# A change to a kernel

A Trainium2 kernel in raw Bass. Each change is traced through the code before it is run; then its result is given, and at the end why.

## The inputs

From the reference program:

~~~python
D_MODEL = 1024
BATCH = 1
SEQ = 512
DEPTH = 1
CHUNK = 64
N_META = 16
D_MIX = D_MODEL
HEAD_DIM = 64
LRU_WIDTH = D_MIX // 4
LRU_HEADS = LRU_WIDTH // HEAD_DIM
CONV_A = 4
LRU_C = 8.0
FOX_WIDTH = D_MIX // 2
FOX_HEADS = FOX_WIDTH // HEAD_DIM
Q_BLOCK = 128
RWKV_WIDTH = D_MIX - LRU_WIDTH - FOX_WIDTH
RWKV_HEADS = RWKV_WIDTH // HEAD_DIM
W_RANK = 64
A_RANK = 64
G_RANK = 128
V_RANK = 32
GN_EPS = 64e-5
A_COLS = 2 * LRU_WIDTH
B_COLS = 3 * FOX_WIDTH + FOX_HEADS
C_COLS = 3 * RWKV_WIDTH + W_RANK + A_RANK + G_RANK
D_IN = A_COLS + B_COLS + C_COLS
C_SPLITS = (RWKV_WIDTH, 2 * RWKV_WIDTH, 3 * RWKV_WIDTH, 3 * RWKV_WIDTH + W_RANK, 3 * RWKV_WIDTH + W_RANK + A_RANK)
D_FF = 2816
CONV_F = 3
EPS = 1e-6
DEPTH_2 = 2
GRID_W = 64
CTX_LEN = 256
A_Q_HEADS = 8
A_KV_HEADS = 2
A_GROUP = A_Q_HEADS // A_KV_HEADS
A_WINDOW = 128
A_BLOCK = 128
B_HEADS = 4
NA_ROWS = 8
NA_COLS = 16
C_CHANNELS = 256
C_CONV_WIDTH = 31
A_Q_W = A_Q_HEADS * HEAD_DIM
A_KV_W = A_KV_HEADS * HEAD_DIM
def setup_inputs(seed=0):
    out = dict(first_inputs(seed))
    for name, value in second_inputs(seed + 1).items():
        if name != "x":
            out[name + "_2"] = value
    return out
def setup_inputs(seed=0):
    import zlib
    import numpy as np
    out = dict(_drawn_inputs(seed))
    spreads = {}
    factors = {'lru_gate_a_b': 29.652,
     'lru_gate_x_b': 8.0,
     'rwkv_w_up': 8.0,
     'rwkv_ln_b': 5.088,
     'ctx_2': 7.267,
     'c_ctx_2': 2.995,
     'b_mod_2': 8.0,
     'a_sink_2': 42.024,
     'nat_bias_2': 64.0,
     'conv_b_2': 8.0,
     'conv_ln_g_2': 22.104,
     'conv_ln_b_2': 53.144}
    for name, (base, spread) in spreads.items():
        noise = np.random.default_rng([zlib.crc32(name.encode()), seed]).standard_normal(out[name].shape)
        drawn = base * np.exp(spread * noise) if base else spread * noise
        out[name] = jnp.asarray(drawn.astype(out[name].dtype))
    for name, factor in factors.items():
        out[name] = (out[name] * factor).astype(out[name].dtype)
    return out
~~~

## The kernel

This version passes the check below. Parts that the changes do not touch are left out, as marked.

~~~python
import collections
from contextlib import ExitStack
import numpy as np
import concourse.bass as bass
from concourse import mybir
F32 = mybir.dt.float32
ALU = mybir.AluOpType
ACT = mybir.ActivationFunctionType
AX = mybir.AxisListType
P = 128
D = 1024
KD = D // P
SEQ = 512
N_META = 16
T1 = SEQ + N_META
HALF1 = T1 // 2
HD = 64
BANK = 512
NEG = -1e30
LRU_W = 256
FOX_W = 512
FOX_HEADS = FOX_W // HD
# ... lines 23 to 27 left out
NCH = T1 // CH
CPT = P // CH
EXP_HALF = float(np.exp(-0.5))
GN_EPS = 64e-5
RMS_EPS = 1e-6
CTX = 256
T2 = SEQ + CTX
NT2 = T2 // P
NTL = SEQ // P
LAYERS = 2
# ... lines 38 to 40 left out
N_EXP = 16
CAP_L = 2 * SEQ // N_EXP
CAP_C = 2 * CTX // N_EXP
# ... lines 44 to 50 left out
BIAS_ROWS = 2 * GRID_H - 1
BIAS_PAD = 128
RING = 8
LENT = (3, 7)
CHUNK = 2048
def constants():
    p = np.arange(P)
    f = np.float32
    parts = {}
    parts["ident"] = np.eye(P)
# ... lines 61 to 66 stand in the diff
    upper_in = same & (p[:, None] <= p[None, :])
    lower = same & (p[:, None] > p[None, :])
    parts["mask_u"] = np.concatenate([-1.0 * upper, 1.0 * upper], 1)
    parts["mask_o"] = np.concatenate([-1.0 * upper_in, 1.0 * upper_in], 1)
    parts["mask_l"] = -1.0 * lower
    parts["chunk_of"] = (p[:, None] // CH == np.arange(CPT)[None, :])
    parts["eye_head"] = (p[:, None] % HD == np.arange(HD)[None, :])
    parts["scan_keep"] = np.broadcast_to(np.arange(T1) % CH != 0, (P, T1))
    first_only = len(parts)
    parts["iota"] = np.broadcast_to(np.arange(CAP_L), (P, CAP_L))
    parts["token"] = p[:, None] + P * np.arange(NT2)[None, :]
    parts["low_half"] = (p[:, None] % HD) // CAP_C
    parts["band"] = np.concatenate([np.where(p[None, :] >= p[:, None], 0, -NEG), np.zeros((P, P + CTX)),
# ... lines 80 to 105 left out
        at, n = {}, 0
# ... lines 107 to 122 left out
    at, n = {}, 0
    for name in names:
        at[name] = n
# ... lines 126 to 137 left out
        self.sem, self.base = sem, 0
    def of(self, n):
        return self.base + n
    def close(self, n):
        self.base += n
class Steps:
    def __init__(self, eng, sem):
        self.eng, self.sem, self.n = eng, sem, 0
# ... lines 146 to 148 left out
    def free(self, ins):
        ins.then_inc(self.sem, 1)
        self.n += 1
# ... lines 152 to 156 left out
class Stream:
# ... lines 158 to 164 left out
        self.ahead, self.loads = [], None
        self.freed_by = {}
        self.before, self.turn = [], []
# ... lines 168 to 187 left out
    def issue(self, sp):
        for dst, src in self.ahead:
            sp.dma_start(dst, src).then_inc(self.loads, 16)
# ... lines 191 to 206 left out
    out, at = [], 0
# ... lines 208 to 220 left out
        def _(pe):
            for i, g in enumerate(groups):
                for n in g.get("needs", ()):
                    k.stream.wait(pe, n)
                if "after" in g:
                    pe.wait_ge(*g["after"])
                if i >= places:
                    before = i - places
                    free = free_v if before % 2 == 0 else free_s
                    pe.wait_ge(free.sem, free.of(turn(before)))
                for out, lhsT, rhs, start, stop in g.get("mm", ()):
                    mm = pe.matmul(out, lhsT, rhs, start=start, stop=stop, skip_group_check=True)
                for out, src, n in g.get("tr", ()):
                    mm = pe.transpose(out, src, k.c("ident")[0:n, 0:n])
                mm.then_inc(ready.sem, 1)
                for n in g.get("last", ()):
                    k.stream.freed(n, ready.sem, ready.of(i + 1))
        @block.vector
        def _(dve):
            steps = k.steps(dve, "v")
            if beside:
                beside[0](dve, steps)
            for i in range(0, len(groups), 2):
                dve.wait_ge(ready.sem, ready.of(i + 1))
                finish(steps, free_v.sem, evacuate(k, "v", i, steps))
            dve.wait_ge(free_v.sem, free_v.of((len(groups) + 1) // 2))
        @block.scalar
        def _(act):
            steps = k.steps(act, "s")
            if beside:
                beside[1](act, steps)
            for i in range(1, len(groups), 2):
                act.wait_ge(ready.sem, ready.of(i + 1))
                finish(steps, free_s.sem, evacuate(k, "s", i, steps))
            if len(groups) > 1:
                act.wait_ge(free_s.sem, free_s.of(len(groups) // 2))
        @block.sync
        def _(sp):
            k.stream.issue(sp)
# ... lines 260 to 269 left out
def copy_out(k, who, out, src, scale=None, bias=None):
    nc = k.nc
    if who == "v":
# ... lines 273 to 276 left out
        if scale is None:
            return nc.vector.tensor_scalar(out, src, bias, None, ALU.add)
        return nc.vector.tensor_scalar(out, src, scale, bias, ALU.mult, ALU.add)
# ... lines 280 to 282 left out
    if bias is not None:
        kw["bias"] = bias
    return nc.scalar.activation(out, src, ACT.Identity, **kw)
def load(k, pairs):
    loads = k.sig["load"]
    with k.nc.Block() as block:
        @block.sync
        def _(sp):
            for dst, src in pairs:
                sp.dma_start(dst, src).then_inc(loads.sem, 16)
# ... lines 293 to 305 stand in the diff
        for c in range(0, KD, 4):
            bank = len(groups) % 8
            groups.append(dict(places=8, tr=[(k.ps[0:P, bank, j * P:j * P + n], src[:, (c + j) * P:(c + j + 1) * P], n)
                                             for j in range(4)]))
            todo.append((bank, c, n, at, which))
    def take(k, who, i, steps):
        bank, c, n, at, which = todo[i]
        return [copy_out(k, who, dst[:, c + j, at:at + n], k.ps[:, bank, j * P:j * P + n],
                         scale(which, c + j), bias(which, c + j) if bias else None) for j in range(4)]
# ... lines 315 to 339 left out
        l, at = batch // 2, n * (batch % 2)
        dst = k.mod[:, l, at:at + n, :].rearrange("p (j b) w -> p j b w", b=2)
        src = bank[:, 2 * P:2 * P + 64].rearrange("p (b j w) -> p j b w", b=2, w=2)[:, 0:self.BATCH]
        add = k.b_mod[:, l, at:at + n].rearrange("p (j b) -> p j b", b=2).unsqueeze(3).to_broadcast([P, self.BATCH, 2, 2])
        return dve.tensor_tensor(dst, src, add, ALU.add)
PROB = 2 * T2
def attention(k, pairs, prob, before=None):
# ... lines 347 to 350 left out
    N = len(pairs)
    NB = len(prob)
    with ExitStack() as ctx:
        sb = k.alloc(ctx)
# ... lines 355 to 358 left out
        S = [k.psf[:, 2 * BANK * h:2 * BANK * (h + 1)] for h in range(2)]
# ... lines 360 to 364 left out
        with nc.Block() as block:
# ... lines 366 to 464 left out
            def _(act):
# ... lines 466 to 487 left out
                act.wait_ge(pt_ready.sem, pt_ready.of(N))
            @block.sync
            def _(sp):
                k.stream.issue(sp)
# ... lines 492 to 497 left out
def rms_scale(k, jobs):
    nc = k.nc
    squared, rooted, meant = k.sig["squared"], k.sig["rooted"], k.sig["meant"]
    with ExitStack() as ctx:
        sb = k.alloc(ctx)
        junk = sb("junk", [P, 2, D])
        ssq = sb("ssq", [P, 8])
        root = sb("root", [P, 8])
        with nc.Block() as block:
            @block.scalar
            def _(act):
                def root_of(i):
                    n = jobs[i][2]
                    act.wait_ge(meant.sem, meant.of(i + 1))
                    act.activation(root[0:n, i:i + 1], ssq[0:n, i:i + 1], ACT.Sqrt).then_inc(rooted.sem, 1)
                for i, (x, out, n, gain, res) in enumerate(jobs):
                    if i >= 2:
                        act.wait_ge(squared.sem, squared.of(i - 1))
                    act.activation(junk[0:n, i % 2, :], x, ACT.Square,
                                   accum_out=ssq[0:n, i:i + 1]).then_inc(squared.sem, 1)
                    if i >= 1:
                        root_of(i - 1)
                root_of(len(jobs) - 1)
            @block.vector
            def _(dve):
                steps = k.steps(dve, "v")
                def scale(i):
                    x, out, n, gain, res = jobs[i]
                    dve.wait_ge(rooted.sem, rooted.of(i + 1))
                    steps(dve.reciprocal(root[0:n, i:i + 1], root[0:n, i:i + 1]))
                    if gain is None:
                        steps.free(dve.tensor_scalar(out, x, root[0:n, i:i + 1], None, ALU.mult))
                    else:
                        steps(dve.scalar_tensor_tensor(out, x, root[0:n, i:i + 1], gain, ALU.mult, ALU.mult))
                        steps.free(dve.tensor_tensor(res, out, res, ALU.add))
                for i, (x, out, n, gain, res) in enumerate(jobs):
                    dve.wait_ge(squared.sem, squared.of(i + 1))
                    dve.tensor_scalar(ssq[0:n, i:i + 1], ssq[0:n, i:i + 1], 1.0 / D, RMS_EPS, ALU.mult,
                                      ALU.add).then_inc(meant.sem, 1)
                    if i >= 1:
                        scale(i - 1)
                scale(len(jobs) - 1)
                steps.join()
            @block.sync
            def _(sp):
                k.stream.issue(sp)
    for s in (squared, rooted, meant):
        s.close(len(jobs))
def halves(ap):
    return ap.rearrange("p (h t) -> p h t", h=2)
def first_block(k):
    nc = k.nc
    stream, c1 = k.stream, k.c1
    with ExitStack() as outer:
        hT = k.hT
        with ExitStack() as ctx:
            sb = k.alloc(ctx)
            OT = sb("OT", [P, 2, T1])
            mixed = sb("mixed", [P, 9, 2, T1])
            xt = k.h1
            flat = xt[:, :, :].rearrange("p t d -> p (t d)")
            forget = flat[0:FOX_HEADS, NT2 * D - T1:NT2 * D]
# ... lines 560 to 585 stand in the diff
        sb = k.alloc(ctx)
        Wend = sb("Wend", [P, 2, NCH])
        with ExitStack() as inner:
            mixer_inputs(k, k.alloc(inner), hT, OT, G, bonusT, kap, bet, kti, rho, bend, kend, vv, Wend, forget)
# ... lines 590 to 596 stand in the diff
def places_of_tokens():
    return [(0, N_META)] + [(N_META + P * j, P) for j in range(NTL)]
def mixer_inputs(k, sb, hT, OT, G, bonusT, kap, bet, kti, rho, bend, kend, vv, Wend, forget):
    nc, c1, c, stream = k.nc, k.c1, k.c, k.stream
    ps = k.ps
    sg_ = k.sig
    ready, taken = sg_["product"], sg_["taken_s"]
    shifted, activated, summed, read_s, read_v = (sg_[n] for n in ("tokens_shifted", "low", "made", "moved", "taken_v"))
    decays, exps, squares, crossed = (sg_[n] for n in ("fine", "fin2", "meant", "meant2"))
    conved, forgot, logged, scaled, tanhed, doubled, rooted, mixed = (sg_[n] for n in (
        "conved", "forgot", "logged", "scaled", "tanhed", "doubled", "rooted", "lru_done"))
    spilled = k.spilled
    pc = sb("pc", [P, 8, T1 + 1])
    t1 = sb("t1", [P, 6, T1])
    cum = sb("cum", [P, 2, T1])[:, :, :]
    logs = sb("logs", [FOX_HEADS, 2, T1])
    stage = sb("stage", [P, STAGES, T1])
# ... lines 614 to 617 left out
    flat = k.h1[:, :, :].rearrange("p t d -> p (t d)")
    PAD = 3
    ya, u, rg, ig = (flat[:, 2 * T1 * i:2 * T1 * (i + 1)].rearrange("p (g t) -> p g t", g=2) for i in range(4))
    at = 8 * T1
# ... lines 622 to 640 left out
    with nc.Block() as block:
        @block.tensor
        def _(pe):
            def project(i):
# ... lines 645 to 650 left out
                if kind == "v":
                    at, m = tokens[j]
                    s = stream.slot(n).rearrange("p (k c) -> p k c", k=KD)
                    for c_ in range(KD):
                        mm = pe.matmul(ps[0:m, bank, 0:256], hT[:, c_, at:at + m], s[:, c_, :], start=c_ == 0, stop=c_ == KD - 1,
                                       skip_group_check=True)
# ... lines 657 to 666 left out
            def product(j, lhsT, rhs):
# ... lines 668 to 674 left out
                for h in range(2):
                    mm = pe.matmul(ps[:, bank + h, 0:HALF1], lhsT, rhs[:, h * HALF1:(h + 1) * HALF1], start=True, stop=True,
                                   skip_group_check=True)
# ... lines 678 to 705 left out
        def _(act):
            steps = k.steps(act, "s")
            def evacuate(i):
# ... lines 709 to 720 left out
                else:
                    m = i - FIRST_STORE
                    if m >= STAGES:
                        s = spilled[m % STAGES]
                        act.wait_ge(s.sem, s.of(16 * (m // STAGES)))
# ... lines 726 to 732 left out
            def read(j, out, func, **kw):
                act.wait_ge(summed.sem, summed.of(j + 1))
                act.activation(halves(out), small(j), func, **kw).then_inc(read_s.sem, 1)
# ... lines 736 to 738 left out
            for i in range(len(jobs)):
# ... lines 740 to 757 left out
                elif i == 5:
                    act.wait_ge(decays.sem, decays.of(3))
                    act.activation(kap, sg, ACT.Exp, scale=-EXP_HALF).then_inc(exps.sem, 1)
                    act.activation(kend, bend, ACT.Exp, scale=-EXP_HALF).then_inc(exps.sem, 1)
# ... lines 762 to 780 left out
                elif i == 20:
                    act.wait_ge(doubled.sem, doubled.of(1))
                    act.activation(w, w, ACT.Sqrt).then_inc(rooted.sem, 1)
            act.wait_ge(rooted.sem, rooted.of(1))
            act.wait_ge(taken.sem, taken.of(len(jobs)))
        @block.vector
        def _(dve):
# ... lines 788 to 861 left out
            for g in range(2):
                dve.wait_ge(summed.sem, summed.of(8 + g + 1))
                dve.tensor_tensor(halves(bonusT[:, g, :]), small(8 + g), halves(vv[:, g, :]), ALU.mult).then_inc(read_v.sem, 1)
# ... lines 865 to 880 left out
            dve.wait_ge(rooted.sem, rooted.of(1))
# ... lines 882 to 886 left out
            dve.tensor_tensor(ig, w, ya, ALU.mult).then_inc(mixed.sem, 1)
            dve.wait_ge(mixed.sem, mixed.of(1))
        @block.gpsimd
        def _(pool):
            def store(m):
                i = FIRST_STORE + m
                n, j, kind, x = jobs[i]
                pool.wait_ge(taken.sem, taken.of(i + 1))
                if kind == "v":
                    t, at = tokens[j][1], SPILL_V + j * FOX_W + 256 * x
                    y = pool.dma_start(k.spill[0:t, at:at + 256], stage[0:t, m % STAGES, 0:256])
                else:
                    at = (SPILL_Q if kind == "q" else SPILL_K) + x * T1
                    y = pool.dma_start(k.spill[:, at:at + T1], stage[:, m % STAGES, :])
                y.then_inc(spilled[m % STAGES].sem, 16)
            for m in range(STORES):
# ... lines 903 to 908 stand in the diff
    for s in (ready, taken):
# ... lines 910 to 916 stand in the diff
    read_s.close(12)
    decays.close(3)
# ... lines 919 to 925 stand in the diff
    NT = NTL + 1
    ns = [P] * NTL + [N_META]
    m = k.h1[:, :, :].rearrange("p a c -> p (a c)")[:, 0:5 * H * P].rearrange("p (a h t) -> p a h t", a=5, h=H)
    q = sb("pw", [P, 3, H, P])
    tkn = sb("tok", [P, 4, RW])
    w = sb("tk", [P, 3, RW])
# ... lines 932 to 939 left out
    made, moved, lifted, widened = (k.sig[n] for n in ("made", "moved", "lifted", "widened"))
    chained, stepped, written = (k.sig[n] for n in ("chained", "stepped", "out_taken"))
    multiplied, collected = k.sig["multiplied"], k.sig["collected"]
    MADE, CHAIN, OUT, MOD = 0, 4, 6, 7
    def steps_of(t):
        n, it = ns[t], t % 2
# ... lines 946 to 958 left out
        def grams(kinds):
            def pe2(pe):
                for a, (l, r) in enumerate(kinds):
                    for p in range(2):
                        for g in range(2):
                            col = ((a % 2) * 2 + g) * P
                            mm = pe.matmul(ps[0:n, 2 * (a // 2) + p, col:col + n], hp(l, g, p), hp(r, g, p), start=True, stop=True,
                                           skip_group_check=True)
# ... lines 967 to 981 left out
        def mm4(bank, lhs, rhs):
            def f(pe):
                for h in range(H):
                    mm = pe.matmul(ps[0:n, bank, h * P:h * P + n], lhs[0:n, h, 0:n], rhs[0:n, h, 0:n], start=True, stop=True,
                                   skip_group_check=True)
# ... lines 987 to 1062 left out
    S = len(lists[0])
    at = lambda t, s: S * t + s + 1
# ... lines 1065 to 1074 left out
    copied, folded = k.sig["copied"], k.sig["folded"]
    with nc.Block() as block:
        @block.tensor
        def _(pe):
            def stage(t, s):
                if s >= 1:
                    pe.wait_ge(moved.sem, moved.of(at(t, s - 1)))
                    pe.wait_ge(lifted.sem, lifted.of(at_act(t, s - 1)))
                elif t >= 1:
                    pe.wait_ge(moved.sem, moved.of(at(t - 1, S - 1)))
                    pe.wait_ge(lifted.sem, lifted.of(at_act(t - 1, S - 1)))
# ... lines 1086 to 1088 left out
            def link(i):
# ... lines 1090 to 1092 left out
                if ch == 0:
                    pe.wait_ge(moved.sem, moved.of(at(t, S - 1)))
                    pe.wait_ge(lifted.sem, lifted.of(at_act(t, S - 1)))
# ... lines 1096 to 1110 left out
                if i + 1 in (CPT * (t + 1), NCH):
                    mm.then_inc(k.sig["out"].sem, 1)
            for n, (t, s, i) in enumerate(slots):
# ... lines 1114 to 1118 left out
                if batch < BATCHES and j < BATCH:
                    chunk = BATCH * batch + j
                    if chunk == 0:
                        pe.wait_ge(copied.sem, copied.of(1))
                    elif j == 0:
                        pe.wait_ge(collected.sem, collected.of(batch))
                    modulation.multiply(pe, chunk, ps[:, MOD, :]).then_inc(multiplied.sem, 1)
                    k.stream.freed(modulation.chunks[chunk], multiplied.sem, multiplied.of(chunk + 1))
                elif batch < BATCHES:
                    pe.wait_ge(copied.sem, copied.of(batch + 2))
                    modulation.fold(pe, rows, ps[:, MOD, :]).then_inc(folded.sem, 1)
        @block.vector
        def _(dve):
# ... lines 1132 to 1136 left out
            for n, (t, s, i) in enumerate(slots):
                if t is not None:
# ... lines 1139 to 1141 left out
                    steps.tell(moved.sem)
                if i is not None:
# ... lines 1144 to 1148 left out
                    if i + 1 in (CPT * (u + 1), NCH):
                        m_ = ns[u]
                        dve.wait_ge(k.sig["out"].sem, k.sig["out"].of(u + 1))
# ... lines 1152 to 1154 left out
                if batch < BATCHES and j == BATCH:
                    dve.wait_ge(folded.sem, folded.of(batch + 1))
                    modulation.collect(dve, batch, ps[:, MOD, :]).then_inc(collected.sem, 1)
            dve.wait_ge(written.sem, written.of(NT))
            dve.wait_ge(collected.sem, collected.of(BATCHES))
        @block.scalar
        def _(act):
            steps = k.steps(act, "s")
            def expand(t):
                n = ns[t]
                if t >= 1:
                    act.wait_ge(made.sem, made.of(at(t - 1, S - 1)))
                act.wait_ge(moved.sem, moved.of(at(t, 0)))
# ... lines 1168 to 1173 left out
            steps.tell(copied.sem)
            for n, (t, s, i) in enumerate(slots):
# ... lines 1176 to 1181 left out
                if batch < BATCHES and j == BATCH - 1:
# ... lines 1183 to 1185 left out
                    act.copy(rows[:, :], ps[:, MOD, 0:2 * P]).then_inc(copied.sem, 1)
                if t is not None and s == 0:
                    expand(t)
            act.wait_ge(copied.sem, copied.of(BATCHES + 1))
        @block.sync
        def _(sp):
# ... lines 1192 to 1197 stand in the diff
    widened.close(NT)
    chained.close(NCH - 1)
    stepped.close(NCH)
    for x in (written, k.sig["out"]):
        x.close(NT)
    multiplied.close(BATCH * BATCHES)
# ... lines 1204 to 1280 stand in the diff
    steps(dve.reciprocal(w, w))
    steps(dve.tensor_tensor(tmp, tmp, w, ALU.mult))
    steps(dve.tensor_tensor(lnw, lnw, tmp, ALU.add))
def forgetting(k, qT, kT, v, decay, mixT):
    c = k.c
    place = places_of_tokens()
    def forbid(t):
        at, n = place[t]
        def work(dve, steps):
            x = decay[0:n, :, at:at + n]
            steps(dve.tensor_tensor(x, x, c("causal")[0:n, 0:n].unsqueeze(1).to_broadcast([n, FOX_HEADS, n]), ALU.add))
# ... lines 1292 to 1294 left out
        at, n = place[t]
# ... lines 1296 to 1306 left out
        sb = k.alloc(ctx)
        attention(k, pairs, [sb("prob", [P, PROB])[:, :] for _ in range(3)])
def mix_out(k, sb, mixT, OT, hT):
    nc, c, c1, ps, psf, stream = k.nc, k.c, k.c1, k.ps, k.psf, k.stream
# ... lines 1311 to 1321 left out
    eps = sb("eps", [P, 1])
    made, copied, taken, rooted, summed = (k.sig[n] for n in ("made", "low", "taken_v", "rooted", "added"))
    rescaled, normed, turned, moved_v, moved_s = (k.sig[n] for n in ("fine", "normed", "turned", "moved", "taken_s"))
    loads = k.sig["load"]
# ... lines 1326 to 1334 left out
    with nc.Block() as block:
        @block.tensor
        def _(pe):
# ... lines 1338 to 1360 left out
            for half in range(2):
                for c_ in range(KD):
                    q = 32 * (c_ % 4)
                    mm = pe.matmul(ps[q:q + 32, 6 + half, :], lhs(c_, 0, 32), weights(half, c_), start=c_ < 4, stop=c_ >= 4,
                                   skip_group_check=True)
            mm.then_inc(made.sem, 1)
            pe.wait_ge(copied.sem, copied.of(1))
            for half in range(2):
                mm = pe.matmul(ps[0:SEEN, 4 + half, :], c("fold")[:, N_META - SEEN:N_META], part[:, half, :], start=True, stop=True,
                               skip_group_check=True)
# ... lines 1371 to 1383 left out
        def _(act):
            steps = k.steps(act, "s")
            def root(which, e, src):
# ... lines 1387 to 1389 left out
                act.activation(q, q, ACT.Sqrt, scale=1.0 / D, bias=eps[0:n, :]).then_inc(rooted.sem, 1)
# ... lines 1391 to 1410 left out
            steps.tell(copied.sem)
# ... lines 1412 to 1456 left out
        def _(sp):
            stream.issue(sp)
# ... lines 1459 to 1471 left out
def feed_down(k, sb, actT):
    nc, c, ps, psf, stream = k.nc, k.c, k.ps, k.psf, k.stream
# ... lines 1474 to 1480 left out
    eps = sb("eps", [P, 2])
# ... lines 1482 to 1485 left out
    ready, done, taken, rooted, meant, rooted2 = (k.sig[n] for n in ("product", "made", "taken_v", "rooted", "meant2", "rooted2"))
    shifted, normed, turned, moved_v, moved_s = (k.sig[n] for n in ("shifted", "normed", "turned", "moved", "taken_s"))
    loads = k.sig["load"]
# ... lines 1489 to 1495 left out
    with nc.Block() as block:
        @block.tensor
        def _(pe):
# ... lines 1499 to 1518 left out
            def moved(n):
# ... lines 1520 to 1547 left out
        def _(act):
            steps = k.steps(act, "s")
            def root(j):
# ... lines 1551 to 1554 left out
            def norm(t):
# ... lines 1556 to 1558 left out
                act.activation(u[:, t, :], y[:, t, :], ACT.Identity, scale=rstd[:, t:t + 1],
                               bias=shift[:, t:t + 1]).then_inc(normed.sem, 1)
# ... lines 1561 to 1636 left out
        def _(sp):
            stream.issue(sp)
# ... lines 1639 to 1644 left out
def feed_up(k, sb, hT, actT):
# ... lines 1646 to 1651 left out
    ready, copied, conved, gelued, mixed = (k.sig[x] for x in ("product", "taken_s", "fine", "low", "taken_v"))
    with nc.Block() as block:
        @block.tensor
        def _(pe):
            for j in range(FT):
                n = k.stream.take()
                k.stream.wait(pe, n)
                if j >= 2:
                    pe.wait_ge(copied.sem, copied.of(j - 1))
                for gv in range(2):
                    w = column_chunk(k, n, gv)
                    for c_ in range(KD):
                        for h in range(2):
                            mm = pe.matmul(k.ps[:, 4 * (j % 2) + 2 * gv + h, 0:HALF], w(c_),
                                           hT[:, c_, FIRST + h * HALF:FIRST + (h + 1) * HALF], start=c_ == 0, stop=c_ == KD - 1,
                                           skip_group_check=True)
                mm.then_inc(ready.sem, 1)
                k.stream.freed(n, ready.sem, ready.of(j + 1))
        @block.scalar
        def _(act):
            steps = k.steps(act, "s")
            def gelu(j):
                act.wait_ge(conved.sem, conved.of(j + 1))
                g = conv[:, j % 2, 0, :]
                act.activation(g, g, ACT.Gelu_apprx_tanh).then_inc(gelued.sem, 1)
            for j in range(FT):
                act.wait_ge(ready.sem, ready.of(j + 1))
                if j >= 2:
                    act.wait_ge(conved.sem, conved.of(j - 1))
                for gv in range(2):
                    b = 4 * (j % 2) + 2 * gv
                    steps.free(act.copy(halves(raw[:, j % 2, gv, :]), k.ps[:, b:b + 2, 0:HALF]))
                steps.tell(copied.sem)
                if j >= 1:
                    gelu(j - 1)
            gelu(FT - 1)
            act.wait_ge(gelued.sem, gelued.of(FT))
# ... lines 1689 to 1715 left out
        def _(sp):
            k.stream.issue(sp)
# ... lines 1718 to 1723 left out
        sb = k.alloc(ctx)
        const2, cols2 = k.const2, k.cols2
        at = {n: (const2, v) for n, v in CONSTS[2][1].items()}
        first, k.at = k.c, at
# ... lines 1728 to 1741 left out
    ready, taken, meant, rooted = sg["product"], sg["taken_v"], sg["meant"], sg["rooted"]
    meant2, rooted2, normed, made, moved = sg["meant2"], sg["rooted2"], sg["normed"], sg["made"], sg["moved"]
# ... lines 1744 to 1753 left out
        sb = k.alloc(ctx)
# ... lines 1755 to 1869 left out
                def _(pool):
                    for t in range(nt):
                        pool.wait_ge(normed.sem, normed.of(t + 1))
                        pool.dma_start(keep[P * t:P * t + P, :], u[:, t, :]).then_inc(sg["kept"].sem, 16)
            @block.sync
            def _(sp):
                k.stream.issue(sp)
                if store is not None:
                    for t in range(nt):
                        sp.wait_ge(normed.sem, normed.of(t + 1))
                        sp.dma_start(store(t), x[:, t, :]).then_inc(stored.sem, 16)
                    sp.wait_ge(stored.sem, stored.of(16 * nt))
# ... lines 1882 to 1897 left out
    ready, totalled, meant, rooted, normed, stored, loads = (sg[n] for n in ("product", "squared", "meant", "rooted", "normed", "stored", "load"))
    with ExitStack() as ctx:
        sb = k.alloc(ctx)
        mean = sb("mean", [P, nt])
        rstd = sb("rstd", [P, nt])
        eps = sb("eps", [P, 1])
# ... lines 1904 to 1906 left out
            def _(pe):
                for t in range(nt):
                    for half in range(2):
                        bank = k.ps[:, 2 * t + half, :]
                        pe.matmul(bank, k.c("ident"), total[:, t, half * BANK:(half + 1) * BANK], start=True, stop=False,
                                  skip_group_check=True)
                        mm = placed(pe, t, half, bank)
                    mm.then_inc(ready.sem, 1)
            @block.scalar
            def _(act):
                steps = k.steps(act, "s")
                steps(act.activation(eps[:, :], k.one, ACT.Identity, scale=LN_EPS))
                for t in range(nt + 1):
                    if t < nt:
                        act.wait_ge(ready.sem, ready.of(t + 1))
                        act.activation(x[:, t, :], sum_of(t), ACT.Identity, accum_out=mean[:, t:t + 1]).then_inc(totalled.sem, 1)
                    if t >= 1:
                        r = rstd[:, t - 1:t]
                        act.wait_ge(meant.sem, meant.of(t))
                        steps(act.activation(x[:, t - 1, :], sum_of(t - 1), ACT.Square, bias=mean[:, t - 1:t], accum_out=r))
                        act.activation(r, r, ACT.Sqrt, scale=1.0 / D, bias=eps[:, :]).then_inc(rooted.sem, 1)
            @block.vector
            def _(dve):
                steps = k.steps(dve, "v")
                dve.wait_ge(loads.sem, loads.of(32))
                for t in range(nt + 1):
                    if t < nt:
                        m = mean[:, t:t + 1]
                        dve.wait_ge(totalled.sem, totalled.of(t + 1))
                        dve.tensor_scalar(m, m, -1.0 / D, None, ALU.mult).then_inc(meant.sem, 1)
                    if t >= 1:
                        s = t - 1
                        r, y = rstd[:, s:s + 1], x[:, s, :]
                        dve.wait_ge(rooted.sem, rooted.of(s + 1))
                        steps(dve.reciprocal(r, r))
                        steps(dve.scalar_tensor_tensor(y, sum_of(s), mean[:, s:s + 1], gb[:, 0, :], ALU.add, ALU.mult))
                        dve.scalar_tensor_tensor(y, y, r, gb[:, 1, :], ALU.mult, ALU.add).then_inc(normed.sem, 1)
                dve.wait_ge(normed.sem, normed.of(nt))
            @block.sync
            def _(sp):
                k.stream.issue(sp)
                for t in range(nt):
                    sp.wait_ge(normed.sem, normed.of(t + 1))
                    sp.dma_start(k.out[0, P * t:P * t + P, :], x[:, t, :]).then_inc(stored.sem, 16)
                sp.wait_ge(stored.sem, stored.of(16 * nt))
# ... lines 1952 to 1956 left out
    made, moved, loads = k.sig["made"], k.sig["moved"], k.sig["load"]
# ... lines 1958 to 1963 left out
        def _(sp):
            for i in range(2):
                sp.dma_start(gb[:, i, :], k.dram["rows2"][l, i].partition_broadcast(P)).then_inc(loads.sem, 16)
            k.stream.issue(sp)
            sp.wait_ge(loads.sem, loads.of(32))
        @block.vector
        def _(dve):
            steps = k.steps(dve, "v")
            for i, (w, c_) in enumerate(todo):
                if i >= 2:
                    dve.wait_ge(made.sem, made.of(i - 1))
                gate = mod[:, 2 * KD + c_:2 * KD + c_ + 4, w:w + 1].to_broadcast([P, 4, P])
                dve.tensor_tensor(diag[:, i % 2, :, :], c("ident").unsqueeze(1).to_broadcast([P, 4, P]), gate,
                                  ALU.mult).then_inc(moved.sem, 1)
            for i, (w, c_) in enumerate(todo):
                dve.wait_ge(made.sem, made.of(i + 1))
                steps.free(dve.tensor_copy(grow[:, w, c_ * P:(c_ + 4) * P], k.ps[:, i, :]))
            steps.join()
        @block.tensor
        def _(pe):
            for i in range(len(todo)):
                pe.wait_ge(moved.sem, moved.of(i + 1))
                pe.matmul(k.ps[:, i, :], c("ones"), diag[:, i % 2, :, :].rearrange("p a q -> p (a q)"), start=True,
                          stop=True).then_inc(made.sem, 1)
# ... lines 1988 to 1991 left out
def layer(k, l, x, mod, a, b):
# ... lines 1993 to 1998 left out
    with ExitStack() as outer:
        z = k.alloc(outer)("z", [P, 2, conv_width(nq)])
        with ExitStack() as inner:
# ... lines 2002 to 2011 left out
            NB = 4
# ... lines 2013 to 2060 left out
    ps, psf = k.ps, k.psf
    ready, taken, loads = k.sig["product"], k.sig["taken_s"], k.sig["load"]
# ... lines 2063 to 2072 left out
    scale = -HD ** -0.5
# ... lines 2074 to 2238 left out
        def _(sp):
            stream.issue(sp)
# ... lines 2241 to 2251 left out
    for half in range(2):
# ... lines 2253 to 2318 left out
def experts(k, sb, l, x, mod, ntq, moe, u, uT):
    nc, c, c2 = k.nc, k.c, k.c2
    ps, psf = k.ps, k.psf
    stream = k.stream
    PAIRS = N_EXP // 2
    C = int(ntq > NTL)
    PARTS = 1 + C
    G = C
# ... lines 2327 to 2371 left out
    with nc.Block() as block:
        @block.tensor
        def _(pe):
# ... lines 2375 to 2458 left out
            def scatter(n):
                for i in range(N_SC):
# ... lines 2461 to 2463 left out
                    pe.matmul(ps[:, MISC + half, :], gtL[:, n % 2, t, :], yeL[:, half * BANK:(half + 1) * BANK], start=True, stop=True,
                              skip_group_check=True).then_inc(scat.sem, 1)
# ... lines 2466 to 2674 left out
        def _(sp):
            stream.issue(sp)
# ... lines 2677 to 2692 left out
    def placed(pe, t, half, bank):
        if t < NTL:
            return pe.matmul(bank, gtL[:, gate_place(LAST), t, :], yeL[:, half * BANK:(half + 1) * BANK], start=False, stop=True,
                             skip_group_check=True)
        return pe.matmul(bank, gtC[:, t - NTL, half, :], yeC[:, :], start=False, stop=True, skip_group_check=True)
    return placed
def route(k, sb, spare, uT, aff, pos, ntq, x, mod, moe, growL, growC):
    nc, c, c2 = k.nc, k.c, k.c2
    made, moved, low = k.sig["made"], k.sig["moved"], k.sig["low"]
    ps = k.ps
    nx = sb("nx", [P, NT2])
    affT, work, one = (x[0:N_EXP, 0:T2] for x in spare[0:3])
# ... lines 2705 to 2713 left out
    parts = [(0, SEQ, CAP_L)] + ([(SEQ, CTX, CAP_C)] if ntq > NTL else [])
    r = c2("router", 0, KD * 32).rearrange("p (k e) -> p k e", k=KD)
    halved, part = k.sig["halved"], spare[4]
    half = ntq * P // 2
    with nc.Block() as block:
        @block.tensor
        def _(pe):
# ... lines 2721 to 2731 left out
            for i in range(len(row_jobs)):
                pe.wait_ge(row_diag.sem, row_diag.of(i + 1))
                out = row_of(i)[1]
                pe.matmul(out, c("ones")[:, 0:out.shape[0]], diag[:, i % 2, :, :].rearrange("p a q -> p (a q)"), start=True,
                          stop=True, skip_group_check=True).then_inc(row_made.sem, 1)
            pe.wait_ge(moved.sem, moved.of(1))
# ... lines 2738 to 2740 left out
            pe.wait_ge(moved.sem, moved.of(2))
# ... lines 2742 to 2746 left out
        def _(act):
            steps = k.steps(act, "s")
            for i, (w, h) in enumerate(row_jobs):
                if i == 1:
                    act.wait_ge(made.sem, made.of(1))
                    act.copy(part[:, 0:half], ps[:, 0, 0:half]).then_inc(halved.sem, 1)
# ... lines 2753 to 2774 left out
        def _(dve):
# ... lines 2776 to 2789 left out
            steps.tell(moved.sem)
# ... lines 2791 to 2803 left out
            dve.sem_inc(moved.sem, 1)
# ... lines 2805 to 2807 left out
        def _(sp):
            k.stream.issue(sp)
# ... lines 2810 to 2815 left out
SIGNALS = ["product", "taken_v", "taken_s", "load", "squared", "rooted", "meant", "meant2", "rooted2", "shifted", "normed", "scores", "row_max", "exp", "probs",
# ... lines 2817 to 2821 left out
    at = RING + sum(LENT[:l])
# ... lines 2823 to 2828 left out
        for l, at in enumerate(moe_at):
# ... lines 2830 to 2837 left out
    out, at = [], 0
# ... lines 2839 to 2842 left out
def program(nc, dram, out):
    k = Kernel()
    k.nc, k.dram, k.out = nc, dram, out
    with ExitStack() as ctx:
        k.ctx = ctx
        k.uid = 0
        def alloc(scope):
            def sb(name, shape, dt=F32):
                k.uid += 1
                return scope.enter_context(nc.sbuf_tensor(f"{name}_{k.uid}", shape, dt))
            return sb
        k.alloc = alloc
        sb = alloc(ctx)
        k.ps = ctx.enter_context(nc.psum_tensor("ps", [P, 8, BANK], F32))
        k.psf = k.ps[:, :, :].rearrange("p b c -> p (b c)")
        k.sig = {n: Signal(ctx.enter_context(nc.semaphore(n))) for n in SIGNALS}
        done = {w: Steps(None, ctx.enter_context(nc.semaphore("steps_" + w))) for w in ("v", "s", "g")}
        def steps(eng, who):
            done[who].eng = eng
            return done[who]
        k.steps = steps
# ... lines 2864 to 2870 left out
            chunks += w2[l * LAYER_CHUNKS:(l + 1) * LAYER_CHUNKS]
            k.moe_at.append(len(chunks))
            chunks += [dram["w_exp"][l, pair, j] for pair in range(N_EXP // 2) for j in range(PAIR_CHUNKS)]
        slots = slot_order(len(chunks), k.whole_ring, k.moe_at)
        k.stream = Stream(ring, loaded, chunks, slots)
        k.stream.limit = k.whole_ring
# ... lines 2877 to 2882 stand in the diff
        k.b_mod = sb("b_mod", [P, LAYERS, 6 * KD])
        k.mod = sb("mod", [P, LAYERS, 6 * KD, 2])
        const = sb("const", [P, CONSTS[0][0].shape[1]])
        k.h1 = sb("h1", [P, NT2, D])
        n_cond, n_const1, n_const2 = KD * Modulation.WIDE, CONSTS[1][0].shape[1], CONSTS[2][0].shape[1]
        cond, const1, cols1, hT = parts_of(n_cond, n_const1, NP1, KD * T1)
        const2, cols2, tokens = parts_of(n_const2, LAYERS * NP2, NT2 * D)
        both = sb("both", [P, max(hT.stop, tokens.stop)])
        k.cond = both[:, cond].rearrange("p (k c) -> p k c", k=KD)
        const1, cols1 = both[:, const1], both[:, cols1]
        k.hT = both[:, hT].rearrange("p (k t) -> p k t", k=KD)
        k.const2, k.cols2 = both[:, const2], both[:, cols2].rearrange("p (l c) -> p l c", l=LAYERS)
        k.tokens_a = both[:, tokens]
        at = {**{n: (const, x) for n, x in CONSTS[0][1].items()}, **{n: (const1, x) for n, x in CONSTS[1][1].items()}}
# ... lines 2897 to 2899 left out
        k.one = const[:, CONSTS[0][1]["ones"][0]:CONSTS[0][1]["ones"][0] + 1]
# ... lines 2901 to 2927 left out
def lay_out(i):
# ... lines 2929 to 2972 left out
    bias = np.zeros((LAYERS, 4, BIAS_ROWS + 1, BIAS_PAD), f)
# ... lines 2974 to 2992 left out
~~~

## The check

Each version is built for the chip and then run in the instruction-level simulator with its race detector on. The run must end, and the outputs must be finite and agree with the reference within bounds. A version can fail by a data race, a semaphore race, a deadlock, NaN or inf, wrong values, a read of memory that it has not written, or a refusal by the build. The simulator fills memory that was never written with NaN and refuses most reads of bytes that still belong to an earlier tile.

## Change 1, to the kernel above

~~~diff
--- before.py
+++ after.py
@@ -61,6 +61,7 @@
     parts["ones"] = np.ones((P, P))
     parts["fold"] = p[:, None] % 32 == np.arange(32)[None, :]
     parts["head_ones"] = (p[:, None] // HD == p[None, :] // HD)
+    parts["head_mean"] = (p[:, None] % 32 // 16 == p[None, :] // HD) / 16
     parts["causal"] = np.where(p[None, :] <= p[:, None], 0, -NEG)
     same = p[:, None] // CH == p[None, :] // CH
     upper = same & (p[:, None] < p[None, :])
@@ -293,13 +294,6 @@
             k.stream.issue(sp)
             sp.wait_ge(loads.sem, loads.of(16 * len(pairs)))
     loads.close(16 * len(pairs))
-def arrive(k, n):
-    loads = k.sig["load"]
-    with k.nc.Block() as block:
-        @block.sync
-        def _(sp):
-            sp.wait_ge(loads.sem, loads.of(16 * n))
-    loads.close(16 * n)
 def to_channels(k, tiles, dst, scale, bias=None):
     groups, todo = [], []
     for src, n, at, which in tiles:
@@ -560,26 +554,25 @@
             rms_scale(k, [(xt[0:N_META, NTL, :], xt[0:N_META, NTL, :], N_META, None, None)] +
                       [(xt[:, j, :], xt[:, j, :], P, None, None) for j in range(NTL)])
             to_channels(k, token_tiles(xt, xt[0:N_META, NTL, :]), hT, lambda w, c: c1("norm_mix_pre", c))
-            delta_rule(k, hT, OT, mixed, forget)
+            decay = flat[:, 0:FOX_HEADS * T1].rearrange("p (h t) -> p h t", h=FOX_HEADS)
+            delta_rule(k, hT, OT, mixed, forget, flat[:, 0:FOX_HEADS * T1])
             k.stream.limit = len(k.stream.chunks)
             mixT = mixed[:, 0:3, :, :].rearrange("p a g t -> p (a g) t")
             v = mixed[:, 3:6, :, :].rearrange("p a g t -> p (a g t)")[:, 0:5 * FOX_W].rearrange("p (t c) -> p t c", t=5)
-            decay = flat[:, 0:FOX_HEADS * T1].rearrange("p (h t) -> p h t", h=FOX_HEADS)
             at = SPILL_K + 3 * T1
             k.stream.ahead = [(hT[:, KD - 1, :], k.spill[:, at:at + T1]),
                               (mixT[:, 0:2, :].rearrange("p g t -> p (g t)"), k.spill[:, 0:2 * T1]),
                               (v[0:N_META, 0, :], k.spill[0:N_META, SPILL_V:SPILL_V + FOX_W]),
                               (v[:, 1:5, :].rearrange("p t c -> p (t c)"), k.spill[:, SPILL_V + FOX_W:SPILL_V + 5 * FOX_W])]
             with ExitStack() as scope:
-                group_norm(k, k.alloc(scope), OT, mixed[:, 8], mixed[:, 7], forget, decay)
-            arrive(k, 5)
+                group_norm(k, k.alloc(scope), OT, mixed[:, 8], mixed[:, 7])
             forgetting(k, hT[:, 0:4, :], hT[:, 4:8, :], v, decay, mixT)
             mix_out(k, sb, mixT, OT, hT)
         feed_forward(k, hT)
 def column_chunk(k, n, j):
     s = k.stream.slot(n).rearrange("p (k c) -> p k c", k=KD)
     return lambda c: s[:, c, j * P:(j + 1) * P]
-def delta_rule(k, hT, OT, mixed, forget):
+def delta_rule(k, hT, OT, mixed, forget, decay):
     nc = k.nc
     kap, bet, kti, rho, bend, kend, vv, G, bonusT = (mixed[:, i] for i in range(9))
     with ExitStack() as ctx:
@@ -590,7 +583,7 @@
         k.stream.ahead = [(hT[:, 0:KD - 1, :].rearrange("p k t -> p (k t)"), k.spill[:, SPILL_Q:SPILL_K + 3 * T1])]
         modulation = Modulation(k)
         with ExitStack() as scope:
-            delta_tiles(k, k.alloc(scope), OT, kap, bet, kti, rho, bend, kend, vv, Wend, modulation)
+            delta_tiles(k, k.alloc(scope), OT, kap, bet, kti, rho, bend, kend, vv, Wend, modulation, decay)
 SPILL_Q, SPILL_K, SPILL_V = 2 * T1, 6 * T1, 10 * T1
 N_SPILL = SPILL_V + 5 * FOX_W
 STAGES = 4
@@ -903,6 +896,7 @@
                 store(m)
             pool.wait_ge(mixed.sem, mixed.of(1))
             pool.dma_start(k.spill[:, 0:2 * T1], flat[:, 6 * T1:8 * T1]).then_inc(spilled[STAGES].sem, 16)
+            pool.dma_start(k.forget_rows.rearrange("(h t) -> h t", h=FOX_HEADS), forget).then_inc(spilled[STAGES].sem, 16)
         @block.sync
         def _(sp):
             stream.issue(sp)
@@ -910,7 +904,7 @@
         s.close(len(jobs))
     for s in range(STAGES):
         spilled[s].close(16 * len(range(s, STORES, STAGES)))
-    spilled[STAGES].close(16)
+    spilled[STAGES].close(32)
     for s in (shifted, activated, read_v, logged, tanhed):
         s.close(2)
     summed.close(14)
@@ -919,7 +913,7 @@
     exps.close(4)
     for s in (squares, crossed, conved, forgot, scaled, doubled, rooted, mixed):
         s.close(1)
-def delta_tiles(k, sb, OT, kap, bet, kti, rho, bend, kend, vv, Wend, modulation):
+def delta_tiles(k, sb, OT, kap, bet, kti, rho, bend, kend, vv, Wend, modulation, decay):
     nc, c = k.nc, k.c
     ps = k.ps
     H = RW_HEADS
@@ -1192,6 +1186,8 @@
             for x in k.spilled:
                 sp.wait_ge(x.sem, x.of(0))
             k.stream.issue(sp)
+            sp.wait_ge(made.sem, made.of(at(NT - 1, S - 2)))
+            sp.dma_start(decay, k.forget_rows.partition_broadcast(P)).then_inc(k.sig["load"].sem, 16)
     for x in (made, moved):
         x.close(S * NT)
     lifted.close(len(shared))
@@ -1204,77 +1200,71 @@
     copied.close(BATCHES + 1)
     for x in (folded, collected):
         x.close(BATCHES)
-def group_norm(k, sb, OT, bonusT, G, forget, decay):
+def group_norm(k, sb, OT, bonusT, G):
     nc, c, c1, ps = k.nc, k.c, k.c1, k.ps
     sq = sb("sq", [P, 2, T1])
-    eps = sb("eps", [P, 1])
-    made, moved, spread, copied, rooted = (k.sig[n] for n in ("made", "moved", "product", "taken_s", "rooted"))
-    N = 2 * FOX_HEADS
-    def sums(g):
+    eps = sb("eps", [P, 2])
+    root = sb("root", [P, HALF1])
+    made, moved, rooted, turned_over, spread, loads = (k.sig[n] for n in ("made", "moved", "rooted", "fine", "product", "load"))
+    SUMS = 4
+    def spread_sums(g):
         return ps[:, 2 * g:2 * g + 2, 0:HALF1]
     with nc.Block() as block:
         @block.tensor
         def _(pe):
-            def head_sums(src, g):
+            for g in range(2):
                 for h in range(2):
-                    mm = pe.matmul(ps[:, 2 * g + h, 0:HALF1], c("head_ones"), src[:, g, h * HALF1:(h + 1) * HALF1], start=True,
+                    mm = pe.matmul(ps[:, 2 * g + h, 0:HALF1], c("head_ones"), OT[:, g, h * HALF1:(h + 1) * HALF1], start=True,
                                    stop=True, skip_group_check=True)
                 mm.then_inc(made.sem, 1)
-            def broadcast(i):
-                h, half = i // 2, i % 2
-                if i >= 4:
-                    pe.wait_ge(copied.sem, copied.of(i - 3))
-                sel = c("ident")[0:FOX_HEADS, h:h + 1].to_broadcast([FOX_HEADS, P])
-                pe.matmul(ps[:, 4 + i % 4, 0:HALF1], sel, forget[:, half * HALF1:(half + 1) * HALF1], start=True,
-                          stop=True).then_inc(spread.sem, 1)
-            for g in range(2):
-                head_sums(OT, g)
-            for i in range(4):
-                broadcast(i)
             for g in range(2):
                 pe.wait_ge(moved.sem, moved.of(g + 1))
-                head_sums(sq, g)
-            for i in range(4, N):
-                broadcast(i)
+                for h in range(2):
+                    b = 32 * (2 * g + h)
+                    mm = pe.matmul(ps[b:b + 32, SUMS, 0:HALF1], c("head_ones")[:, 0:P:4], sq[:, g, h * HALF1:(h + 1) * HALF1],
+                                   start=True, stop=True, skip_group_check=True)
+            mm.then_inc(made.sem, 1)
+            pe.wait_ge(turned_over.sem, turned_over.of(1))
+            for g in range(2):
+                for h in range(2):
+                    b = slice(32 * (2 * g + h), 32 * (2 * g + h) + 32)
+                    mm = pe.matmul(ps[:, 2 * g + h, 0:HALF1], c("head_mean")[b, :], root[b, :], start=True, stop=True,
+                                   skip_group_check=True)
+                mm.then_inc(spread.sem, 1)
         @block.scalar
         def _(act):
-            def copy(i):
-                h, half = i // 2, i % 2
-                act.wait_ge(spread.sem, spread.of(i + 1))
-                act.copy(decay[:, h, half * HALF1:(half + 1) * HALF1], ps[:, 4 + i % 4, 0:HALF1]).then_inc(copied.sem, 1)
-            for i in range(4):
-                copy(i)
+            steps = k.steps(act, "s")
+            steps(act.activation(eps[:, 1:2], k.one, ACT.Sqrt))
             act.wait_ge(moved.sem, moved.of(2))
-            for g in range(2):
-                act.wait_ge(made.sem, made.of(3 + g))
-                act.activation(halves(sq[:, g, :]), sums(g), ACT.Sqrt, scale=1.0 / HD, bias=eps[:, :]).then_inc(rooted.sem, 1)
-            for i in range(4, N):
-                copy(i)
-            act.wait_ge(copied.sem, copied.of(N))
+            act.wait_ge(made.sem, made.of(3))
+            act.activation(root[:, :], ps[:, SUMS, 0:HALF1], ACT.Sqrt, scale=1.0 / HD, bias=eps[:, 0:1]).then_inc(rooted.sem, 1)
         @block.vector
         def _(dve):
             steps = k.steps(dve, "v")
-            steps.free(dve.memset(eps[:, :], GN_EPS))
+            steps.free(dve.memset(eps[:, 0:1], GN_EPS))
             for g in range(2):
                 x = OT[:, g, :]
                 dve.wait_ge(made.sem, made.of(g + 1))
-                steps(dve.scalar_tensor_tensor(halves(x), sums(g), -1.0 / HD, halves(x), ALU.mult, ALU.add))
+                steps(dve.scalar_tensor_tensor(halves(x), spread_sums(g), -1.0 / HD, halves(x), ALU.mult, ALU.add))
                 dve.tensor_tensor(sq[:, g, :], x, x, ALU.mult).then_inc(moved.sem, 1)
+            dve.wait_ge(rooted.sem, rooted.of(1))
+            dve.reciprocal(root[:, :], root[:, :]).then_inc(turned_over.sem, 1)
             for g in range(2):
-                x, y = OT[:, g, :], sq[:, g, :]
-                dve.wait_ge(rooted.sem, rooted.of(g + 1))
-                steps(dve.reciprocal(y, y))
-                steps(dve.tensor_tensor(x, x, y, ALU.mult))
+                x = OT[:, g, :]
+                dve.wait_ge(spread.sem, spread.of(g + 1))
+                steps(dve.tensor_tensor(halves(x), halves(x), spread_sums(g), ALU.mult))
                 steps(dve.scalar_tensor_tensor(x, x, c1("rwkv_ln_w", g), bonusT[:, g, :], ALU.mult, ALU.add))
                 steps(dve.scalar_tensor_tensor(x, x, c1("rwkv_ln_b", g), G[:, g, :], ALU.add, ALU.mult))
         @block.sync
         def _(sp):
             k.stream.issue(sp)
-    made.close(4)
-    for s in (moved, rooted):
+            sp.wait_ge(loads.sem, loads.of(80))
+    loads.close(80)
+    made.close(3)
+    for s in (moved, spread):
         s.close(2)
-    for s in (spread, copied):
-        s.close(N)
+    for s in (rooted, turned_over):
+        s.close(1)
 def log1p_fix(dve, steps, z, w, lnw, tmp):
     steps(dve.tensor_scalar(tmp, w, -1.0, None, ALU.add))
     steps(dve.tensor_tensor(tmp, z, tmp, ALU.subtract))
@@ -2877,6 +2867,7 @@
         k.stream.loads = k.sig["load"].sem
         k.spill = nc.dram_tensor("spill", (P, N_SPILL), F32).ap()
         k.spilled = [Signal(ctx.enter_context(nc.semaphore(f"spilled{i}"))) for i in range(STAGES + 1)]
+        k.forget_rows = nc.dram_tensor("forget_rows", (FOX_HEADS * T1,), F32).ap()
         k.rows = nc.dram_tensor("token_rows", (T2, D), F32).ap()
         k.sums = nc.dram_tensor("token_sums", (T2, D), F32).ap()
         k.back = [Signal(ctx.enter_context(nc.semaphore(f"back{t}"))) for t in range(NT2)]
~~~

### Trace

1. The diff, in order.
- `constants()` gains `head_mean` [128,128].
- `arrive` goes, with its wait and close of `load`.
- `first_block`: `decay` (h1 columns 0:8*528 = 0:4224) is named earlier and passed to `delta_rule`. `group_norm` loses two arguments and the `arrive(k, 5)` call goes.
- `delta_rule` and `delta_tiles` carry `decay`.
- `mixer_inputs`: the Pool queue stores `forget` to DRAM `forget_rows`, with `spilled[STAGES]` += 16. Its close goes from 16 to 32.
- `delta_tiles`: SP waits on `made`, then broadcasts `forget_rows` into `decay`, with `load` += 16.
- `group_norm`: sums go to bank 4 in four quadrants, a `root` tile [128,264] is added, spread goes to banks 0 to 3, the signals are made 3, moved 2, spread 2, rooted 1, fine 1, and there is a wait and close of `load` at 80.
- `program`: DRAM tensor `forget_rows` (4224 elements).

2. Values of `head_mean`. `c("head_ones")[:, 0:P:4]` picks columns 0,4,...,124: 32 columns, of which the first 16 belong to head 0 and the last 16 to head 1. Block b of bank 4 therefore holds the head 0 sum in rows b..b+15 and the head 1 sum in rows b+16..b+31. `head_mean` row p is 1/16 where `p % 32 // 16 == column // 64`, so contracting 32 rows adds 16 equal values times 1/16. Channel 0 gets head 0 and channel 127 gets head 1. The spread is right. The constant's 512 bytes per partition are small; the list that places this name in a constants group is left out.

3. Do the quadrant matmuls destroy one another? For (g,h) = (0,0), (0,1), (1,0), (1,1), b is 0, 32, 64, 96, all in bank 4 with `start=True`. The Trainium skill (PSUM) says a first matmul clears bits only in the quadrants written, so the groups are independent. These have full rows and different column tiles. The later matmuls contract rows b..b+31, with `head_mean[b]` and `root[b]` in the same quadrant. They are different row tiles of one tiling mode, which must not write one bank and quadrant without an order between them, but their banks are 0, 1, 2, 3. That closes it.

4. The `group_norm` signals. PE: made 1 and 2 after the OT sums. After moved 1 and moved 2, the sums of squares follow and made becomes 3. ACT waits `moved.of(2)` and `made.of(3)`, reads bank 4, and sets rooted 1. DVE waits rooted 1, takes the reciprocal, and sets fine 1. PE waits fine 1 and writes banks 0 and 1 (spread 1), then 2 and 3 (spread 2). DVE waits `spread.of(g + 1)` each time. Do the new writes to banks 0 to 3 meet old reads? DVE's subtract from those banks is before moved, which PE has waited for. Does DVE reading banks 0 and 1 collide with PE on 2 and 3? The banks differ. `eps[:, 0:1]` is written by the DVE memset ahead of moved 2. `eps[:, 1:2]` has only ACT as writer. The closes 3, 2, 2, 1, 1 match the counts. No cycle appears.

5. The store of `forget`. It occupies h1 columns 5616:6144, rows 0:8. Pool issues it after `mixed.of(1)`; the line that writes `forget` is left out, so its order against `mixed` rests on unseen text. `spilled[STAGES]` now gets 16+16 = 32, closed at 32. In `delta_tiles`, `for x in k.spilled: sp.wait_ge(x.sem, x.of(0))` waits for the full 32 before SP issues the broadcast. Reading `forget_rows` is therefore ordered after its write. The row layout h*528+t matches `decay` viewed as (h t).

6. The destination in `delta_tiles`. `m` is h1 columns 0:5*H*P = 0:2560 with H = 4, inside 0:4224. SP waits `made.of(at(NT - 1, S - 2))`: PE has finished the next-to-last stage of tile 4, value S*4+S-1. Does a later stage still touch `m`? The stage bodies that would tell are left out, so this stays open and carries no finding. `forget` at 5616 and up is outside the destination.

7. The count on `load`. `k.stream.loads = k.sig["load"].sem`, and `issue` gives +16 per entry of `ahead`. Before the change:
- `delta_rule` sets one entry, the hT chunks 0 to 6, issued in `delta_tiles`: 16.
- `first_block` sets four entries (hT chunk 7, mixT, v row 0, v rows 1:5), issued in `group_norm`: 64.
- Total 80, equal to `arrive(k, 5)`.

After the change, all five remain in the lists and `sp.dma_start(decay, ...).then_inc(k.sig["load"].sem, 16)` adds a sixth on the same semaphore. The total is 96.

8. Could a wait or close elsewhere absorb the sixth? `delta_tiles`' printed tail closes made, moved, lifted, widened, chained, stepped, written, out, multiplied, copied, folded and collected. Its printed SP body has no wait on `load` after the broadcast. The new tail of `group_norm` is `sp.wait_ge(loads.sem, loads.of(80))` and `loads.close(80)`, the old number. No printed line accounts for the extra 16.

9. What that wait means. With base B, six transfers count towards B+96 and the wait asks for B+80. The Trainium skill (DMA) states that DMAs are not ordered by their queue, and that when in-flight DMAs share a semaphore, one's early increments fill another's count. Hence B+80 can be met by different sets of finished transfers, or by parts of several. The wait is satisfiable by different sets of increments, with 16 more not ordered with it.

10. Consequences after the wait. `forgetting` reads hT, v, `decay` and mixT, and one of these may still be landing: a data race on its bytes. The base is also left at B+80 while the semaphore reaches B+96, so the next user that waits `of(16 * n)` passes one DMA early. Both follow from, and come later than, the wait in `group_norm`. Neither is a deadlock, since the count only overshoots.

11. Weighing. The arithmetic and banks of the new norm hold. The overlap of `decay` with `m` cannot be settled from the printed lines and would come earlier if real. The certain fault is the 80 where 96 is issued. It is present on every schedule and is met at the SP wait in `group_norm`, before the readers in `forgetting`. The forecast is a semaphore race at that wait, with a data race on the late transfer's destination as the alternative report.

Verdict before the run: it fails with a semaphore race (chance of passing: 4 in 100).

### Result

The version failed with a semaphore race.

~~~text
SemaphoreRace: SP (I-3340) waits for semaphore $103 load >= 192, which can be met by SP (I-3250) (incremented it to 144), SP (I-3320) (incremented it to 160), SP (I-3321) (incremented it to 176), SP (I-3322) (incremented it to 192) and also by SP (I-3320) (incremented it to 160), SP (I-3321) (incremented it to 176), SP (I-3322) (incremented it to 192), SP (I-3323) (incremented it to 208): on hardware the wait may pass after either.
~~~

## Trying a fix

Steps 7 to 9 found this. With base 112, `load >= 192` is `loads.of(80)`. SP I-3250 (to 144) is the added broadcast, and I-3320 to I-3323 are the four later loads, ending at 208. The repair must wait for and close 96.

~~~diff
--- before.py
+++ after.py
@@ -1259,6 +1259,6 @@
         def _(sp):
             k.stream.issue(sp)
-            sp.wait_ge(loads.sem, loads.of(80))
-    loads.close(80)
+            sp.wait_ge(loads.sem, loads.of(96))
+    loads.close(96)
     made.close(3)
     for s in (moved, spread):
~~~

Six transfers of 16 raise `load` from 112 to 208, so the wait now needs every increment and leaves none outside. The base also advances by the full 96, which keeps later `load` waits aligned. No space or instruction is added. The remaining risk is step 6: left-out stage bodies may still use `m` when the broadcast overwrites it, though such a data race would have come before the first fault. Chance of passing: 88 in 100.

The patched version passed the check.

The run confirms that counting and closing all six transfers removes the race, and no second fault showed; the patched version was not run on a chip. The patch cures the fault and keeps the whole change. The wait and the close were patched together, so neither is proven alone. The forecast's worry about `m` did not come true in the simulator.

## Why change 1 failed

The message says that `load >= 192` can be met with the broadcast I-3250 or without it, by the last load I-3323 in its place. The rule behind it is that, when a wait counts DMAs in flight, an increment outside the count is safe only when it is ordered after the wait or after the increments counted. The last transfer here is neither. Before the change, `arrive(k, 5)` was exact, as only five transfers existed. A chip would be exposed too: `forgetting` or `mix_out` could read a destination before the transfer into it lands (not run).

The trace in hindsight. The forecast was right, by the right cause; steps 7 to 9 decided it. Step 10 says that `forgetting` reads `mixT`, which no printed line shows: `mixT` is passed to both `forgetting` and `mix_out`, and the reload fills only its first two groups. Step 10's second fault, the base left 16 short by `loads.close(80)`, is gone in the patched version.

Steps 5 and 6 left open the writer of `forget` and the overlap of `decay` with `m`, both on omitted lines. The patched version keeps those accesses, and the simulator raised nothing there; that settles nothing for a chip.

To carry over. When a change adds a DMA on a semaphore that other in-flight loads share, recount every increment since the last close, even where the constant is carried over from removed code. Where the base is used again, the closes must add up to the total, and a wait that counts DMAs in flight may leave out only increments that are ordered after it or after the increments it counts.
